# A change to a kernel

A Trainium2 kernel in raw Bass. Each change is traced through the code before it is run; then its result is given, and at the end why.

## The inputs

From the reference program:

~~~python
D_MODEL = 1024
BATCH = 1
SEQ = 256
DEPTH = 1
HEAD_DIM = 64
MOBA_HEADS = 8
MOBA_BLOCK = 256
MOBA_TOPK = 3
MOBA_Q_CHUNK = 16
SWA_Q_HEADS = 8
SWA_KV_HEADS = 2
SWA_WINDOW = 128
MEM_LEN = 256
XATTN_HEADS = 4
XATTN_HEAD_DIM = 128
N_GROUPS = 4
EXPERTS_PER_GROUP = 8
EXPERT_TOPK = 2
D_EXPERT = 256
RMS_EPS = 1e-6
NEG = -1e30
MOBA_WIDTH = MOBA_HEADS * HEAD_DIM
SWA_Q_WIDTH = SWA_Q_HEADS * HEAD_DIM
SWA_KV_WIDTH = SWA_KV_HEADS * HEAD_DIM
IN_SPLITS = (MOBA_WIDTH, MOBA_WIDTH, MOBA_WIDTH,
             SWA_Q_WIDTH, SWA_KV_WIDTH, SWA_KV_WIDTH,
             D_MODEL, D_MODEL)
IN_WIDTH = sum(IN_SPLITS)
kernel_name = "hybrid_moba_swa_gated_hiermoe"
_drawn_inputs = setup_inputs
def setup_inputs(seed: int = 0) -> dict:
    key = jax.random.key(seed)
    ks = jax.random.split(key, 24)
    L, D = DEPTH, D_MODEL
    f32 = jnp.float32
    nrm = lambda k, shape, fan_in: jax.random.normal(k, shape, f32) * (fan_in ** -0.5)
    gain = lambda k, shape: 1.0 + 0.02 * jax.random.normal(k, shape, f32)
    return {
        "x": jax.random.normal(ks[0], (BATCH, SEQ, D), f32),
        "mem": jax.random.normal(ks[1], (BATCH, MEM_LEN, D), f32),
        "mix_norm_g": gain(ks[2], (L, D)),
        "w_in": nrm(ks[3], (L, D, IN_WIDTH), D),
        "moba_out_w": nrm(ks[4], (L, MOBA_WIDTH, D), MOBA_WIDTH),
        "swa_out_w": nrm(ks[5], (L, SWA_Q_WIDTH, D), SWA_Q_WIDTH),
        "swa_sinks": 0.5 * jax.random.normal(ks[6], (L, SWA_Q_HEADS), f32),
        "mix_out_w": nrm(ks[7], (L, D, D), D),
        "xattn_norm_g": gain(ks[8], (L, D)),
        "mem_norm_g": gain(ks[9], (L, D)),
        "xattn_wq": nrm(ks[10], (L, D, XATTN_HEADS * XATTN_HEAD_DIM), D),
        "xattn_wkv": nrm(ks[11], (L, D, 2 * XATTN_HEADS * XATTN_HEAD_DIM), D),
        "xattn_wo": nrm(ks[12], (L, XATTN_HEADS * XATTN_HEAD_DIM, D), XATTN_HEADS * XATTN_HEAD_DIM),
        "ffn_norm_g": gain(ks[13], (L, D)),
        "router_group_w": nrm(ks[14], (L, D, N_GROUPS), D),
        "router_group_b": 0.01 * jax.random.normal(ks[15], (L, N_GROUPS), f32),
        "router_expert_w": nrm(ks[16], (L, D, N_GROUPS * EXPERTS_PER_GROUP), D),
        "router_expert_b": 0.01 * jax.random.normal(ks[17], (L, N_GROUPS * EXPERTS_PER_GROUP), f32),
        "expert_w_gate": nrm(ks[18], (L, N_GROUPS, EXPERTS_PER_GROUP, D, D_EXPERT), D),
        "expert_w_up": nrm(ks[19], (L, N_GROUPS, EXPERTS_PER_GROUP, D, D_EXPERT), D),
        "expert_w_down": nrm(ks[20], (L, N_GROUPS, EXPERTS_PER_GROUP, D_EXPERT, D), D_EXPERT),
        "final_norm_g": gain(ks[21], (D,)),
    }
def setup_inputs(seed=0):
    import zlib
    import numpy as np
    out = dict(_drawn_inputs(seed))
    spreads = {}
    factors = {'xattn_norm_g': 8.0,
     'mem_norm_g': 8.0,
     'router_group_b': 200.0,
     'router_expert_b': 42.488,
     'final_norm_g': 20.814,
     'ffn_norm_g': 8.0}
    for name, (base, spread) in spreads.items():
        noise = np.random.default_rng([zlib.crc32(name.encode()), seed]).standard_normal(out[name].shape)
        drawn = base * np.exp(spread * noise) if base else spread * noise
        out[name] = __import__('jax').numpy.asarray(drawn.astype(out[name].dtype))
    for name, factor in factors.items():
        out[name] = (out[name] * factor).astype(out[name].dtype)
    return out
~~~

## The kernel

This version passes the check below. Parts that the changes do not touch are left out, as marked.

~~~python
from contextlib import ExitStack
import concourse.bass as bass
from concourse import mybir
P = 128
def hybrid_layer(nc, x, mem, mix_norm_g, w_in, moba_out_w, swa_out_w, swa_sinks, mix_out_w, xattn_norm_g,
                 mem_norm_g, xattn_wq, xattn_wkv, xattn_wo, ffn_norm_g, router_group_w, router_group_b,
                 router_expert_w, router_expert_b, expert_w_gate, expert_w_up, expert_w_down,
                 final_norm_g, out):
    F32, F32R = mybir.dt.float32, mybir.dt.float32r
    I32, U32 = mybir.dt.int32, mybir.dt.uint32
    ALU, ACT, AX = mybir.AluOpType, mybir.ActivationFunctionType, mybir.AxisListType
    T, D = x.shape[1], x.shape[2]
    TT, KD = T // P, D // P
    HD, HEADS, WINDOW = 64, 8, 128
    PAIRS = HEADS // 2
    XH = 4
    XSCALE = float(P) ** -0.5
    NG, EPG = expert_w_gate.shape[1], expert_w_gate.shape[2]
    NE, FE = NG * EPG, expert_w_gate.shape[4]
    KF = FE // P
    WIN = 32
    QE = P // WIN
    QUADS = NE // QE
    ROUNDS = T // WIN
    EPS, NEG, BIG = 1e-6, -1e30, -3e38
    UNLISTED = 1000
    CW = 256
    HK = 4
    SK = T + WINDOW
# ... lines 30 to 52 left out
    NC, NH = len(kinds), len(halves)
    at = {k: kinds.index(k) for k in kinds}
# ... lines 55 to 58 left out
            return sum(ON_DVE.get(k, 0) for k in kinds[:c + 1])
        return sum(k not in ON_DVE for k in kinds[:c + 1])
    NW, NS = 3, 3
# ... lines 62 to 70 stand in the diff
        s = slot_of_chunk(i)
        nth = sum(slot_of_chunk(n) == s for n in range(i))
# ... lines 73 to 76 left out
    RUN = 4
# ... lines 78 to 82 left out
    with ctx:
        place = [(nc.sbuf_base + 63) // 64 * 64]
        def region(nbytes):
            place[0] += nbytes
            assert place[0] <= nc.sbuf_usable_end
            return place[0] - nbytes
        def sb(name, shape, dt, offset=None):
            n = 4
            for s in shape[1:]:
# ... lines 92 to 166 stand in the diff
        g_idx, e_idx = small("g_idx", [P, TT, 8], U32), small("e_idx", [P, TT, 8], U32)
        g_idf, e_idf = small("g_idf", [P, TT, 8]), small("e_idf", [P, TT, 8])
# ... lines 169 to 205 stand in the diff
        ACC = ((PO[0], PJ[1]), (PO[1], PT[1]))
        HID_T, SEL_T = PT[0][:, 0:KF * P], SC[1][:, 0:T]
        NT_BANKS = (PT[0], PT[1], SC[0], SC[1])
        NT_BANKS3 = (SC[0], SC[1], PT[1], PO[1])
# ... lines 210 to 216 left out
        c_ident, c_ones, c_misc, c_gain, c_sink_ps, c_sink = (
            sem(n) for n in ("c_ident", "c_ones", "c_misc", "c_gain", "c_sink_ps", "c_sink"))
        c_gain_ps = sem("c_gain_ps")
        hi_done, lo_done, half_done, ev_act, ev_dve = (
            sem(n) for n in ("hi_done", "lo_done", "half_done", "ev_act", "ev_dve"))
        sq_done, ms_done, rs_done, xn_done, x0n_done = (
            sem(n) for n in ("sq_done", "ms_done", "rs_done", "xn_done", "x0n_done"))
        nt_ps, nt_hi, nt_lo = (sem(n) for n in ("nt_ps", "nt_hi", "nt_lo"))
        s_ps, s_bias, s_max, s_exp, s_inv, s_norm, pt_ps, pt_sb, pv_ps, mix_hi, mix_lo = (
            sem(n) for n in ("s_ps", "s_bias", "s_max", "s_exp", "s_inv", "s_norm", "pt_ps", "pt_sb", "pv_ps",
                             "mix_hi", "mix_lo"))
        sig_done, mg_part, mg_sum, mg_hi, mg_lo = (
            sem(n) for n in ("sig_done", "mg_part", "mg_sum", "mg_hi", "mg_lo"))
        xscale_set = sem("xscale_set")
        xs_ps, xs_max, xs_exp, xs_inv, xs_norm, xpt_ps, xpt_act, xpt_dve, xpv_ps, ox_hi, ox_lo = (
            sem(n) for n in ("xs_ps", "xs_max", "xs_exp", "xs_inv", "xs_norm", "xpt_ps", "xpt_act", "xpt_dve",
                             "xpv_ps", "ox_hi", "ox_lo"))
        h3_act, h3_dve, r_ew, r_weight, r_posm, r_slots, w_step, logits_ps = (
# ... lines 235 to 237 left out
        sel_made, gather_ps, moe_x_sb, selT_ps, selT_sb, chunk_used, silu_done, hid_done = (
            sem(n) for n in ("sel_made", "gather_ps", "moe_x_sb", "selT_ps", "selT_sb", "chunk_used",
                             "silu_done", "hid_done"))
        hidT_ps, hidT_sb, y_act, y_dve, y0_ps = (
            sem(n) for n in ("hidT_ps", "hidT_sb", "y_act", "y_dve", "y0_ps"))
# ... lines 243 to 247 left out
        MEM_NORM, X2_NORM, X3_NORM = 1, 2, 3
        V1 = last["vx"]
        def sq_count(n, t):
            return 2 * n + t + 1 if n in (0, MEM_NORM) else 4 + 4 * (n - X2_NORM) + 3 + t
# ... lines 252 to 254 left out
        UNITS = 2 * PAIRS
# ... lines 256 to 260 left out
        def _(sp):
# ... lines 262 to 269 left out
            def load_experts(i, body):
                q, c = divmod(i, MOE_CHUNKS)
                s, e0 = slot_of_chunk(i), (body * BODY_QUADS + q) * QE
                if c < GU_CHUNKS:
                    kh, e = divmod(c, QE)
                    dst = slots[s][:].rearrange("p (j n) -> p j n", j=2)
                    sp.dma_start(dst[:, 0:1], wg_v[kh, :, bass.ds(e0 + e, 1), :]).then_inc(moe_in[s], 16)
                    sp.dma_start(dst[:, 1:2], wu_v[kh, :, bass.ds(e0 + e, 1), :]).then_inc(moe_in[s], 16)
                else:
                    kt, pair = divmod(c - GU_CHUNKS, 2)
                    dst = slots[s][:].rearrange("p (e d) -> p e d", e=2)
                    for i in range(2):
                        sp.dma_start(dst[:, i:i + 1], wd_v[kt, :, bass.ds(e0 + 2 * pair + i, 1), :])\
                            .then_inc(moe_in[s], 16)
            for g in range(NW):
                load_half(g)
            sp.dma_start(gains_moe[:], ffn_norm_g[0].rearrange("(h p r) -> p h r", p=P, r=RUN)).then_inc(gm_in, 16)
            sp.dma_start(mem_raw[:], mem[0].rearrange("(t p) d -> p t d", p=P)).then_inc(mem_in, 16)
            sp.dma_start(wr[:, :, 0:NG], router_group_w[0].rearrange("(k p) n -> p k n", p=P)).then_inc(wr_in, 16)
            sp.dma_start(wr[:, :, NG:NG + NE], router_expert_w[0].rearrange("(k p) n -> p k n", p=P))\
                .then_inc(wr_in, 16)
            prefetched = 0
            for g in range(NW, NH):
                load_half(g)
# ... lines 294 to 327 stand in the diff
            sp.wait_ge(trips_set, 1)
            total = sp.value_load(trips[0:1, 0:1], min_val=BODIES, max_val=BODIES * ROUNDS)
            with sp.Fori(1, total) as body:
                for i in range(BODY_CHUNKS):
                    sp.wait_ge(chunk_used, body * BODY_CHUNKS + previous_user(i) + 1)
                    load_experts(i, body % BODIES)
            sp.wait_ge(sel_made, total * (2 * BODY_QUADS))
# ... lines 335 to 343 left out
        def _(pool):
# ... lines 345 to 351 left out
            for kind in range(2):
                pool.iota(dist[:, kind, 0:P], [[1, P]], base=0, channel_multiplier=-1,
                          allow_small_or_imprecise_dtypes=True).then_inc(c_misc, 1)
                pool.iota(dist[:, kind, P:SK], [[1, T]], base=-P, channel_multiplier=-1,
                          allow_small_or_imprecise_dtypes=True).then_inc(c_misc, 1)
            pool.wait_ge(c_misc, 6)
            for kind in range(2):
                pool.affine_select(out=dist[:, kind, 0:P], in_=dist[:, kind, 0:P], compare_op=ALU.is_ge,
                                   fill=NEG, base=0, pattern=[[-1, P]], channel_multiplier=1).then_inc(c_misc, 1)
                pool.affine_select(out=dist[:, kind, P:SK], in_=dist[:, kind, P:SK], compare_op=ALU.is_ge,
                                   fill=NEG, base=P, pattern=[[-1, T]], channel_multiplier=1).then_inc(c_misc, 1)
            pool.wait_ge(c_misc, 10)
            pool.affine_select(out=dist[:, 1, P:SK], in_=dist[:, 1, P:SK], compare_op=ALU.is_gt, fill=NEG,
# ... lines 365 to 377 stand in the diff
                    pool.tensor_tensor(rnorm[:, n, t:t + 1], mean_eps[:, n, t:t + 1], mhalf[:, 0:1], ALU.pow)\
                        .then_inc(rs_done, 1)
# ... lines 380 to 382 left out
            pool.tensor_tensor(wrg[:], wr[:], gains[:, X3_NORM].unsqueeze(2).broadcast_to([P, KD, NG + NE]),
                               ALU.mult).then_inc(c_misc, 1)
            inverse_root(MEM_NORM)
            for j in range(UNITS):
                pool.wait_ge(s_inv, j + 1)
                for tt in range(TT):
                    cols = slice(0, P) if tt == 0 else slice(P, SK)
                    for hh in range(2):
                        i = 2 * tt + hh
                        pool.tensor_scalar(scores[:, j % 2, hh, cols], scores[:, j % 2, hh, cols],
                                           rinv[:, j % 2, i:i + 1], 1.0, ALU.mult, ALU.mult).then_inc(s_norm, 1)
            inverse_root(X2_NORM)
            for h in range(XH):
                pool.wait_ge(xs_inv, h + 1)
# ... lines 397 to 404 stand in the diff
                nonlocal written
                op.then_inc(w_step, 1)
                written += 1
                pool.wait_ge(w_step, written)
            pool.wait_ge(r_ew, 1)
            for t in range(TT):
                pool.tensor_scalar(wfirst[:, t], iota_e[:], e_idf[:, t, 0:1], ew[:, 0, t:t + 1], ALU.is_equal,
                                   ALU.mult).then_inc(w_step, 1)
# ... lines 413 to 418 left out
        def _(act):
# ... lines 420 to 423 left out
            act.dma_start(br[:, 0:NG], router_group_b).then_inc(small_in, 16)
            act.dma_start(br[:, NG:NG + NE], router_expert_b).then_inc(small_in, 16)
            def squares(n, src, t, half, junk=xn):
                cols = slice(half * 512, (half + 1) * 512)
                act.activation(junk[:, t, cols], src, ACT.Square, scale=float(D) ** -0.5,
                               accum_out=mean_sq[:, n, t, half:half + 1]).then_inc(sq_done, 1)
            def whole_squares(n, rows, t):
# ... lines 431 to 442 stand in the diff
                    k = 2 * u + i
                    op = act.activation(hi[:, k], NT_BANKS[u][:, i * T:(i + 1) * T], ACT.Copy,
                                        scale=gains[:, n, k:k + 1])
                op.then_inc(nt_hi, 1)
            def split_hi(g):
                if g >= NH:
                    return
# ... lines 450 to 456 stand in the diff
                act.wait_ge(half_done, 2 * c + 2)
                if k == "qa":
                    op = act.activation(qa[:, 2 * i:2 * i + 2], two, ACT.Copy, scale=float(HD) ** -0.5)
# ... lines 460 to 465 left out
                elif k == "kvb":
                    for g in range(2):
                        for half in range(2):
                            act.activation(kb2[half * HD:(half + 1) * HD, g], src[g * HD:(g + 1) * HD, 0:T], ACT.Copy)
# ... lines 470 to 476 stand in the diff
                elif k == "qx":
                    op = act.activation(qx[:, 2 * i:2 * i + 2], two, ACT.Copy)
# ... lines 479 to 576 left out
            def xexponentials(h):
                act.wait_ge(xs_max, 2 * h + 2)
                for tt in range(TT):
                    act.activation(xprob[:, h, tt], XS_BANKS[h][:, tt * T:(tt + 1) * T], ACT.Exp,
                                   scale=xscale[:, tt:tt + 1], bias=xnmax[:, h, tt:tt + 1],
                                   accum_out=xsum[:, h, tt:tt + 1]).then_inc(xs_exp, 1)
# ... lines 583 to 592 left out
            for h in range(XH):
                if h % 2 == 0:
                    act.wait_ge(xpt_ps, h + 1)
                    if h:
                        act.wait_ge(xpv_ps, h - 1)
                    act.activation(xpT[:, 0], PT[0][:], ACT.Copy).then_inc(xpt_act, 1)
                if h:
                    ox_out_hi(h - 1)
            ox_out_hi(XH - 1)
            split_hi(2 * V1 + 4)
# ... lines 603 to 609 stand in the diff
            for t in range(TT):
                row_squares(X3_NORM, xres, t, 0)
# ... lines 612 to 615 left out
            for t in range(TT):
                act.wait_ge(rs_done, 2 * X3_NORM + t + 1)
                for h in range(2):
                    half = slice(h * (D // 2), (h + 1) * (D // 2))
                    if KH == 2:
                        src = xres[:, t, half].rearrange("p (q r) -> p r q", r=RUN)
                        dst = xg[:, t, half].rearrange("p (r q) -> p r q", r=RUN)
                    else:
                        runs = slice(h * (RUN // 2), (h + 1) * (RUN // 2))
                        src = xres[:, t].rearrange("p (q r) -> p r q", r=RUN)[:, runs]
# ... lines 626 to 628 left out
            for t in range(TT):
                act.activation(g_exp[:, t], g_log[:, t, 0:NG], ACT.Exp, bias=g_neg[:, t:t + 1],
                               accum_out=g_sum[:, t:t + 1]).then_inc(r_exp, 1)
# ... lines 632 to 634 left out
            total = act.value_load(trips[0:1, 0:1], min_val=BODIES, max_val=BODIES * ROUNDS)
            with act.Fori(0, total) as body:
# ... lines 637 to 648 stand in the diff
                    squares(4, ACC[t][half][:], t, half, fin_rows)
# ... lines 650 to 656 stand in the diff
            def means(n, t):
                dve.wait_ge(sq_done, sq_count(n, t))
                dve.tensor_scalar(mean_eps[:, n, t:t + 1], mean_sq[:, n, t, 0:1], mean_sq[:, n, t, 1:2], EPS,
# ... lines 660 to 673 left out
                op.then_inc(nt_lo, 1)
            def split_lo(g):
# ... lines 676 to 682 stand in the diff
                dve.wait_ge(s_ps, j + 1)
                if j >= 2:
                    dve.wait_ge(pt_ps, j - 1)
                for hh in range(2):
                    h = 2 * (j % PAIRS) + hh
                    dve.scalar_tensor_tensor(out=scores[:, b, hh], in0=dist[:, int(swa)], scalar=2.0 ** -(h + 1),
                                             in1=SC[hh][:, 0:SK], op0=ALU.mult, op1=ALU.add).then_inc(s_bias, 1)
# ... lines 690 to 728 left out
            dve.tensor_copy(sinks[:], PO[1][:, 0:HEADS]).then_inc(c_sink, 1)
            dve.tensor_scalar(nsinks[:], PO[1][:, 0:HEADS], -1.0, None, ALU.mult).then_inc(c_gain, 1)
            dve.tensor_copy(br_all[:], PO[1][:, HEADS:HEADS + NG + NE]).then_inc(c_gain, 1)
            dve.wait_ge(c_sink, 1)
            dve.wait_ge(c_gain, 3)
            for c in range(FIRST_UNDER):
                split_lo(2 * c + 2)
# ... lines 736 to 742 stand in the diff
                    bias_and_max(i)
                split_lo(2 * c + 2)
# ... lines 745 to 821 left out
            for h in range(XH):
                if h % 2:
                    dve.wait_ge(xpt_ps, h + 1)
                    if h > 1:
                        dve.wait_ge(xpv_ps, h - 1)
                    dve.tensor_copy(xpT[:, 1], PT[1][:]).then_inc(xpt_dve, 1)
# ... lines 828 to 830 left out
            ox_out_lo(XH - 1)
            split_lo(2 * V1 + 4)
# ... lines 833 to 839 stand in the diff
                dve.wait_ge(half_done, 2 * c + half + 1)
                add_residual((PT if half else PJ)[c % 2], m * CW)
# ... lines 842 to 847 left out
            def mark(ts, op):
                op.then_inc(r_step, 1)
                steps[0] += 1
                for t in ts:
                    done[t] = steps[0]
            def after(ts):
                dve.wait_ge(r_step, max(done[t] for t in ts))
            both_tiles = range(TT)
# ... lines 856 to 908 left out
                                  iota_s, ALU.is_equal).then_inc(sel_made, 1)
            one_hots(slice(0, QE))
# ... lines 911 to 918 stand in the diff
            dve.tensor_scalar(trips[:], nover[:], float(BODIES), float(BODIES), ALU.mult, ALU.add).then_inc(trips_set, 1)
            dve.wait_ge(r_exp, 2 * TT)
# ... lines 921 to 923 left out
            mark(both_tiles, dve.reciprocal(ew[:, 0], den[:]))
            after(both_tiles)
            dve.tensor_tensor(ew[:, 1], ew[:, 0], e2[:], ALU.mult).then_inc(r_ew, 1)
            dve.wait_ge(c_gain, 3)
            dve.wait_ge(gm_in, 16)
            dve.wait_ge(trips_set, 1)
            total = dve.value_load(trips[0:1, 0:1], min_val=BODIES, max_val=BODIES * ROUNDS)
            with dve.Fori(0, total) as body:
                for q in range(BODY_QUADS):
                    n = body * BODY_QUADS + q
# ... lines 934 to 961 stand in the diff
            for t in range(TT):
                dve.wait_ge(rs_done, 2 * 4 + t + 1)
                dve.scalar_tensor_tensor(out=fin_rows[:, t, 512:], in0=ACC[t][1][:], scalar=rnorm[:, 4, t:t + 1],
                                         in1=fin_g[:, 512:], op0=ALU.mult, op1=ALU.mult).then_inc(fin_dve, 1)
        @block.tensor
        def _(pe):
# ... lines 968 to 990 left out
            def half_chunk(g, hi, lo, ready=None, before=0, tiles=1):
                c, h = divmod(g, 2)
                kind, b = kinds[c], g % NS
                own = kind in ("merge", "xo")
# ... lines 995 to 1001 left out
                opens, closes = own or h == 0, own or h == 1
                for k in range(HK):
# ... lines 1004 to 1010 stand in the diff
                        start, stop = opens and k == 0 and j == 0, closes and k == HK - 1
                        if kind in ("va", "vx", "mix", "xo"):
# ... lines 1013 to 1020 left out
            def pair_scores(j):
# ... lines 1022 to 1026 left out
                for tt in range(TT):
                    for hh in range(2):
                        rows = slice(hh * HD, (hh + 1) * HD)
# ... lines 1030 to 1140 left out
            half_chunk(X + 3, oxT_hi, oxT_lo)
            transpose_residual(NT_BANKS3, 2, evac_count(NC - 1) - 1)
# ... lines 1143 to 1149 stand in the diff
            logits((0, 1))
            transpose_residual(NT_BANKS3, 3, evac_count(NC - 1))
# ... lines 1152 to 1157 left out
            def copy_residual(half):
                for t in range(TT):
                    op = pe.matmul(ACC[t][half][:], ident[:], xres[:, t, half * 512:(half + 1) * 512], start=True,
# ... lines 1161 to 1167 stand in the diff
            pe.matmul(LISTED[:, NE:2 * NE], ones_r[:], both[:, 0], start=False, stop=True, skip_group_check=True)\
                .then_inc(pos_ps, 1)
            pe.matmul(COUNTS[:, 0:NE], ones_r[:], both[:, 0], start=True, stop=False)
            pe.matmul(COUNTS[:, 0:NE], ones_r[:], both[:, 1], start=False, stop=True).then_inc(pos_ps, 1)
# ... lines 1172 to 1187 left out
            with pe.Fori(0, total) as body:
                for q in range(BODY_QUADS):
                    n = body * BODY_QUADS + q
                    for k in range(KD):
# ... lines 1192 to 1198 left out
                                pe.wait_ge(moe_in[slot_of_chunk(i)], landed(i, body))
                        for e in range(QE):
# ... lines 1201 to 1213 stand in the diff
                    for k in range(KF):
                        op = pe.transpose(HID_T[:, k * P:(k + 1) * P], hid[:, k * P:(k + 1) * P], ident[:])
# ... lines 1216 to 1220 left out
                    def down(half, kt):
# ... lines 1222 to 1226 left out
                            if half == 1 and e % 2 == 1:
                                op.then_inc(chunk_used, 1)
# ... lines 1229 to 1235 stand in the diff
                    down(0, 0)
                    pe.wait_ge(selT_sb, n + 1)
# ... lines 1238 to 1241 left out
                    pe.wait_ge(y_act, n + 1)
# ... lines 1243 to 1264 left out
    for i, (shape, dtype) in enumerate(_OUTS):
# ... lines 1266 to 1271 left out
~~~

## The check

Each version is built for the chip and then run in the instruction-level simulator with its race detector on. The run must end, and the outputs must be finite and agree with the reference within bounds. A version can fail by a data race, a semaphore race, a deadlock, NaN or inf, wrong values, a read of memory that it has not written, or a refusal by the build. The simulator fills memory that was never written with NaN and refuses most reads of bytes that still belong to an earlier tile. The race detector takes semaphore waits and drains, with what follows from them, as order. Queue order serves between TensorE's matmuls and transposes, except in the row-tile case below; on another engine it does not order a compute instruction's write after an earlier compute instruction's read, whatever the distance. It also counts as data races, when nothing orders them, two engines on one PSUM bank and 32-partition quadrant, reads included; two matmuls from different row tiles of one tiling mode into one bank and quadrant; and two Pool instructions in which different Q7 cores both read or both write the same 16 partitions, the cores being counted from each operand's start partition. A wait on an engine's compute instruction covers its earlier compute instructions. Most reads of SBUF or PSUM bytes last written under another tensor's name are refused, padding included.

## Change 1, to the kernel above

~~~diff
--- before.py
+++ after.py
@@ -62,9 +62,9 @@
     GU_CHUNKS, MOE_CHUNKS = KD, KD + KF * 2
     BODY_QUADS = 4
     BODIES, BODY_CHUNKS = QUADS // BODY_QUADS, BODY_QUADS * MOE_CHUNKS
-    SLOTS = 22
+    SLOTS = 24
     def slot_of_chunk(i):
-        return i % SLOTS if i < 2 * SLOTS else i - 2 * SLOTS + 9
+        return i % SLOTS
     def loads_of_slot(s):
         return sum(slot_of_chunk(i) == s for i in range(BODY_CHUNKS))
     def landed(i, body):
@@ -92,75 +92,86 @@
                 n *= s
             offset = region((n + 31) // 32 * 32) if offset is None else offset
             return nc.alloc_sbuf_tensor_at(name, shape, dt, offset=offset)
-        slot_at = [region(8192) for _ in range(11)]
-        mem_raw = sb("mem_raw", [P, TT, D], F32, slot_at[8])
-        mixT_hi = sb("mixT_hi", [P, 2 * PAIRS, T], F32R, slot_at[9])
-        mixT_lo = sb("mixT_lo", [P, 2 * PAIRS, T], F32R, slot_at[10])
+        slot_at = [region(8192) for _ in range(8)]
+        mem_at = region(8192)
+        mem_raw = sb("mem_raw", [P, TT, D], F32, mem_at)
+        kb2 = sb("kb2", [P, 2, T], F32, mem_at)
+        vb = sb("vb", [P, TT, P], F32, mem_at + 2048)
+        probT = sb("probT", [P, 2, SK], F32, mem_at + 3072)
+        r3 = region(16384)
+        gates = sb("gates", [P, 2 * KD, T], F32, r3)
+        wr = sb("wr", [P, KD, NG + NE], F32, r3)
+        mix_at = region(16384)
+        mixT_hi = sb("mixT_hi", [P, 2 * PAIRS, T], F32R, mix_at)
+        mixT_lo = sb("mixT_lo", [P, 2 * PAIRS, T], F32R, mix_at + 8192)
+        h2T_hi = sb("h2T_hi", [P, KD, T], F32R, mix_at)
+        h2T_lo = sb("h2T_lo", [P, KD, T], F32R, mix_at + 8192)
+        r2 = region(16384)
+        qa = sb("qa", [P, PAIRS, T], F32, r2)
+        ka = sb("ka", [P, PAIRS, T], F32, r2 + 4096)
+        va = sb("va", [P, TT, HEADS * HD], F32, r2 + 8192)
+        qb = sb("qb", [P, PAIRS, T], F32, r2 + 12288)
+        memT_hi = sb("memT_hi", [P, KD, T], F32R, r2)
+        memT_lo = sb("memT_lo", [P, KD, T], F32R, r2 + 8192)
+        sc_at = region(8192)
+        scores = sb("scores", [P, 2, 2, SK], F32, sc_at)
+        g_rows = sb("g_rows", [4 * KD, P], F32, sc_at)
+        xprob = sb("xprob", [P, XH, TT, T], F32, sc_at)
         w_at = region(NW * HK * CW * 4)
         w_raw = sb("w_raw", [P, NW, HK, CW], F32, w_at)
-        w_hi = sb("w_hi", [P, NS, HK, CW], F32R)
-        w_lo = sb("w_lo", [P, NS, HK, CW], F32R)
-        xres_at = region(8192)
-        xres = sb("xres", [P, TT, D], F32, xres_at)
-        xn_at = region(8192)
-        xn = sb("xn", [P, TT, D], F32, xn_at)
-        xg = sb("xg", [P, TT, D], F32, xn_at)
+        spare_at = region(4096)
+        ring_at = [region(8192) for _ in range(NS)]
+        w_hi = [sb(f"w_hi{b}", [P, HK, CW], F32R, a) for b, a in enumerate(ring_at)]
+        w_lo = [sb(f"w_lo{b}", [P, HK, CW], F32R, a + 4096) for b, a in enumerate(ring_at)]
         r1 = region(16384)
         hT_hi = sb("hT_hi", [P, KD, T], F32R, r1)
         hT_lo = sb("hT_lo", [P, KD, T], F32R, r1 + 8192)
         mgT_hi = sb("mgT_hi", [P, KD, T], F32R, r1)
         mgT_lo = sb("mgT_lo", [P, KD, T], F32R, r1 + 8192)
-        h2T_hi = sb("h2T_hi", [P, KD, T], F32R, slot_at[9])
-        h2T_lo = sb("h2T_lo", [P, KD, T], F32R, slot_at[10])
         oxT_hi = sb("oxT_hi", [P, XH, T], F32R, r1)
         oxT_lo = sb("oxT_lo", [P, XH, T], F32R, r1 + 8192)
-        r2 = region(16384 + 2048 + 1024)
-        r3 = region(16384)
-        slot_at += [r2, r2 + 8192, r3, r3 + 8192]
-        slot_at += [w_at + 4096 + n * 8192 for n in range(4)] + [r1]
-        qa = sb("qa", [P, PAIRS, T], F32, r2)
-        ka = sb("ka", [P, PAIRS, T], F32, r2 + 4096)
-        va = sb("va", [P, TT, HEADS * HD], F32, r2 + 8192)
-        qb = sb("qb", [P, PAIRS, T], F32, r2 + 12288)
-        kb2 = sb("kb2", [P, 2, T], F32, r2 + 16384)
-        vb = sb("vb", [P, TT, P], F32, r2 + 18432)
-        memT_hi = sb("memT_hi", [P, KD, T], F32R, r2)
-        memT_lo = sb("memT_lo", [P, KD, T], F32R, r2 + 8192)
-        gates = sb("gates", [P, 2 * KD, T], F32, r3)
-        qx = sb("qx", [P, XH, T], F32, r3)
-        kx = sb("kx", [P, XH, T], F32, r3 + 4096)
-        vx = sb("vx", [P, TT, XH * P], F32, r3 + 8192)
-        xpT = sb("xpT", [P, 2, 2 * T], F32, r3 + 12288)
-        sc_at = region(6144 + 3072)
-        scores = sb("scores", [P, 2, 2, SK], F32, sc_at)
-        probT = sb("probT", [P, 2, SK], F32, sc_at + 6144)
-        g_rows = sb("g_rows", [4 * KD, P], F32, sc_at)
-        xprob = sb("xprob", [P, XH, TT, T], F32, sc_at)
-        h3T = sb("h3T", [P, KD, T], F32, sc_at)
-        ones_r = sb("ones_r", [P, P], F32R, sc_at + 8192)
-        below_r = sb("below_r", [P, P], F32R, sc_at + 8192 + 512)
-        slot_at += [sc_at, xres_at]
+        xpT = sb("xpT", [P, 2, 2 * T], F32, r1 + 4096)
+        h3T = [sb(f"h3T{u}", [P, 2, T], F32, r1 + (4096, 6144, 12288, 14336)[u]) for u in range(4)]
+        xres_at = region(8192)
+        xres = sb("xres", [P, TT, D], F32, xres_at)
+        slot_at += [mem_at, r3, r3 + 8192, mix_at, mix_at + 8192, r2, r2 + 8192, sc_at, w_at, w_at + 8192, *ring_at,
+                    r1, r1 + 8192, xres_at]
         slots = [sb(f"moe_slot{s}", [P, 2048], F32, a) for s, a in enumerate(slot_at)]
-        assert len(slots) == SLOTS
-        moe_x = sb("moe_x", [P, KD, P], F32, r1 + 8192)
-        sel = sb("sel", [P, TT, QE, WIN], F32, r1 + 12288)
-        selw = sb("selw", [P, TT, QE, WIN], F32, r1 + 13312)
-        junk3 = [sb(f"junk3{half}", [P, TT, 512], F32, r1 + (8192, 12288)[1 - half]) for half in range(2)]
-        selwT = sb("selwT", [P, T], F32, r1 + 14336)
-        silu_g = sb("silu_g", [P, FE], F32, r1 + 15360)
-        hid = sb("hid", [P, FE], F32, r2 + 16384)
-        hidT = sb("hidT", [P, KF, P], F32, r2 + 17408)
-        fin_g = sb("fin_g", [P, D], F32, slot_at[8])
+        assert len(slots) == SLOTS and spare_at == w_at + 12288
+        xn_at = region(8192)
+        xn = sb("xn", [P, TT, D], F32, xn_at)
+        qx = sb("qx", [P, XH, T], F32, xn_at)
+        kx = sb("kx", [P, XH, T], F32, xn_at + 4096)
+        xg = sb("xg", [P, TT, D], F32, xn_at)
+        own = region(6272)
+        moe_x = sb("moe_x", [P, 4, P], F32, own)
+        y0_sb = sb("y0_sb", [P, 512], F32, own)
+        y1_sb = sb("y1_sb", [P, 512], F32, own + 2048)
+        hid = sb("hid", [P, FE], F32, own + 2048)
+        hidT = sb("hidT", [P, KF, P], F32, own + 2048)
+        selwT = sb("selwT", [P, T], F32, own + 4096)
+        sel = sb("sel", [P, TT, QE, WIN], F32, own + 5120)
+        dist = sb("dist", [P, 2, SK], F32, own)
+        vx = sb("vx", [P, TT, XH * P], F32, own)
+        ones = sb("ones", [P, P], F32, own + 3072)
+        below = sb("below", [P, P], F32, own + 3584)
+        ones_r = sb("ones_r", [P, P], F32R, own + 4096)
+        below_r = sb("below_r", [P, P], F32R, own + 4608)
+        wrg = sb("wrg", [P, KD, NG + NE], F32, own + 5120)
         fin_rows = sb("fin_rows", [P, TT, D], F32, slot_at[0])
-        rt = w_at
-        def small(name, shape, dt=F32):
-            nonlocal rt
-            n = 4
-            for s in shape[1:]:
-                n *= s
-            rt += (n + 31) // 32 * 32
-            assert rt <= w_at + HK * CW * 4
-            return nc.alloc_sbuf_tensor_at(name, shape, dt, offset=rt - (n + 31) // 32 * 32)
+        fin_half = sb("fin_half", [P, TT, 512], F32, slot_at[1])
+        fin_g = sb("fin_g", [P, D], F32, slot_at[2])
+        def packed(at, end):
+            def tile(name, shape, dt=F32):
+                nonlocal at
+                n = 4
+                for s in shape[1:]:
+                    n *= s
+                at += (n + 31) // 32 * 32
+                assert at <= end
+                return nc.alloc_sbuf_tensor_at(name, shape, dt, offset=at - (n + 31) // 32 * 32)
+            return tile
+        small = packed(own, own + 2048)
         logit = small("logit", [P, TT, NE])
         g_log = small("g_log", [P, TT, 8])
         g_top, e_top = small("g_top", [P, TT, 8]), small("e_top", [P, TT, 8])
@@ -169,37 +180,32 @@
         g_exp, g_sum, g_neg = small("g_exp", [P, TT, 4]), small("g_sum", [P, TT]), small("g_neg", [P, TT])
         other, e_log = small("other", [P, TT, NG]), small("e_log", [P, TT, NG, EPG])
         e_neg, e2 = small("e_neg", [P, TT]), small("e2", [P, TT])
+        picked, both = small("picked", [P, TT, 2, NE]), small("both", [P, TT, NE], F32R)
+        small = packed(own + 2048, own + 4096)
         den, ew = small("den", [P, TT]), small("ew", [P, 2, TT])
-        picked, both = small("picked", [P, TT, 2, NE]), small("both", [P, TT, NE], F32R)
-        wfirst, wboth = small("wfirst", [P, TT, NE]), small("wboth", [P, TT, NE])
-        posm = small("posm", [P, TT, NE])
+        wfirst = small("wfirst", [P, TT, NE])
         cmax, over, nover = small("cmax", [P, 1]), small("over", [P, 8]), small("nover", [P, 1])
-        trips = small("trips", [P, 1], I32)
+        wboth, posm = sb("wboth", [P, TT, NE], F32), sb("posm", [P, TT, NE], F32)
+        trips = sb("trips", [P, 1], I32)
         ident = sb("ident", [P, P], F32)
-        below = sb("below", [P, P], F32)
-        ones = sb("ones", [P, P], F32)
-        gains = sb("gains", [P, 4, KD], F32)
         gains_moe = sb("gains_moe", [P, KH, RUN], F32)
-        dist_at = region(2 * SK * 4 + KD * (NG + NE) * 4)
-        dist = sb("dist", [P, 2, SK], F32, dist_at)
-        wr = sb("wr", [P, KD, NG + NE], F32, r3)
-        wrg = sb("wrg", [P, KD, NG + NE], F32, dist_at + 2 * SK * 4)
-        y_sb = sb("y_sb", [P, D], F32, dist_at)
-        br, br_all = sb("br", [1, NG + NE], F32), sb("br_all", [P, NG + NE], F32)
-        sink_row = sb("sink_row", [1, HEADS], F32)
-        sinks, nsinks = sb("sinks", [P, HEADS], F32), sb("nsinks", [P, HEADS], F32)
+        br_all = sb("br_all", [P, NG + NE], F32)
         iota_e = sb("iota_e", [P, NE], F32)
-        iota_rw = sb("iota_rw", [P, ROUNDS], F32)
         iota_place = sb("iota_place", [P, WIN], F32)
         mean_sq = sb("mean_sq", [P, 4 + 1, TT, 2], F32)
         mean_eps, rnorm = (sb(n, [P, 4 + 1, TT], F32) for n in ("mean_eps", "rnorm"))
-        xscale = sb("xscale", [P, TT], F32)
         mhalf = sb("mhalf", [P, TT], F32)
-        nmax = sb("nmax", [P, 2, 2, 2], F32)
-        rsum, rinv = sb("rsum", [P, 2, 4], F32), sb("rinv", [P, 2, 4], F32)
-        sink_arg, sink_exp = sb("sink_arg", [P, 2, 4], F32), sb("sink_exp", [P, 2, 4], F32)
-        xmax, xnmax = sb("xmax", [P, XH, TT], F32), sb("xnmax", [P, XH, TT], F32)
-        xsum, xinv = sb("xsum", [P, XH, TT], F32), sb("xinv", [P, XH, TT], F32)
+        br = sb("br", [1, NG + NE], F32, mix_at)
+        sink_row = sb("sink_row", [1, HEADS], F32, mix_at + 256)
+        early = packed(spare_at, spare_at + 4096)
+        gains = early("gains", [P, 4, KD])
+        sinks, nsinks = early("sinks", [P, HEADS]), early("nsinks", [P, HEADS])
+        xscale = early("xscale", [P, TT])
+        nmax = early("nmax", [P, 2, 2, 2])
+        rsum, rinv = early("rsum", [P, 2, 4]), early("rinv", [P, 2, 4])
+        sink_arg, sink_exp = early("sink_arg", [P, 2, 4]), early("sink_exp", [P, 2, 4])
+        xmax, xnmax = early("xmax", [P, XH, TT]), early("xnmax", [P, XH, TT])
+        xsum, xinv = early("xsum", [P, XH, TT]), early("xinv", [P, XH, TT])
         PJ, SC, PT, PO = ([ctx.enter_context(nc.psum_tensor(f"{n}{i}", [P, 512], F32)) for i in range(2)]
                           for n in ("proj", "score", "probt", "attno"))
         LOGIT, LISTED, COUNTS = SC[0], SC[1], PT[0]
@@ -294,34 +300,33 @@
                 if g >= 12 and g % 3 == 0 and prefetched < 8:
                     load_experts(prefetched, 0)
                     prefetched += 1
-                if prefetched == 8 and g > 2 * at["kx"] + 1:
-                    sp.wait_ge(xn_done, 1 + TT)
+                if g == 2 * at["merge"] + 2:
+                    sp.wait_ge(pv_ps, UNITS)
                     load_experts(8, 0)
-                    prefetched = 9
+                if g in (2 * at["kx"] + 4, 2 * at["kx"] + 6):
+                    sp.wait_ge(mg_lo, 4)
+                    load_experts(9 + (g - 2 * at["kx"] - 4) // 2, 0)
                 if g in (2 * V1 + 3, 2 * V1 + 4):
                     sp.wait_ge(half_done, 2 * last["qx"] + 2)
-                    load_experts(prefetched, 0)
-                    prefetched += 1
-            assert prefetched == 11
+                    load_experts(11 + g - 2 * V1 - 3, 0)
+            assert prefetched == 8
             sp.wait_ge(half_done, 2 * V1 + 2)
-            load_experts(11, 0)
-            load_experts(12, 0)
-            sp.wait_ge(xs_ps, XH)
             load_experts(13, 0)
-            sp.wait_ge(xpv_ps, XH)
             load_experts(14, 0)
+            sp.wait_ge(xpt_ps, XH)
+            load_experts(15, 0)
             sp.wait_ge(lo_done, NH)
-            load_experts(15, 0)
-            sp.wait_ge(half_done, NH - 1)
             load_experts(16, 0)
-            sp.wait_ge(half_done, NH)
-            for i in range(17, 20):
-                load_experts(i, 0)
+            load_experts(17, 0)
+            for b in range(NS):
+                sp.wait_ge(half_done, NH - NS + b + 1)
+                load_experts(18 + b, 0)
             sp.wait_ge(logits_ps, 1)
-            load_experts(20, 0)
+            load_experts(21, 0)
+            load_experts(22, 0)
             sp.wait_ge(xg_done, 2 * TT)
             sp.wait_ge(res_copied, 1)
-            load_experts(21, 0)
+            load_experts(23, 0)
             for i in range(SLOTS, BODY_CHUNKS):
                 sp.wait_ge(chunk_used, previous_user(i) + 1)
                 load_experts(i, 0)
@@ -365,13 +370,14 @@
                                base=WINDOW - P, pattern=[[1, T]], channel_multiplier=-1).then_inc(c_misc, 1)
             pool.iota(iota_e[:], [[1, NE]], base=0, channel_multiplier=0,
                       allow_small_or_imprecise_dtypes=True).then_inc(c_misc, 1)
-            pool.iota(iota_rw[:], [[WIN, ROUNDS]], base=UNLISTED, channel_multiplier=0,
-                      allow_small_or_imprecise_dtypes=True).then_inc(c_misc, 1)
             pool.iota(iota_place[:], [[1, WIN]], base=UNLISTED, channel_multiplier=0,
                       allow_small_or_imprecise_dtypes=True).then_inc(c_misc, 1)
             pool.wait_ge(c_ones, 1)
             pool.affine_select(out=below[:], in_=ones[:], compare_op=ALU.is_gt, fill=0.0, base=0,
                                pattern=[[1, P]], channel_multiplier=-1).then_inc(c_misc, 1)
+            pool.wait_ge(c_misc, 14)
+            pool.tensor_copy(ones_r[:], ones[:]).then_inc(c_misc, 1)
+            pool.tensor_copy(below_r[:], below[:]).then_inc(c_misc, 1)
             def inverse_root(n):
                 for t in range(TT):
                     pool.wait_ge(ms_done, 2 * n + t + 1)
@@ -397,8 +403,6 @@
                 for tt in range(TT):
                     pool.tensor_scalar(xprob[:, h, tt], xprob[:, h, tt], xinv[:, h, tt:tt + 1], 1.0,
                                        ALU.mult, ALU.mult).then_inc(xs_norm, 1)
-            pool.tensor_copy(ones_r[:], ones[:]).then_inc(c_misc, 1)
-            pool.tensor_copy(below_r[:], below[:]).then_inc(c_misc, 1)
             inverse_root(X3_NORM)
             written = 0
             def then(op):
@@ -431,12 +435,9 @@
                 act.activation(xn[:, t], rows[:, t], ACT.Square, scale=float(D) ** -0.5,
                                accum_out=mean_sq[:, n, t, 0:1]).then_inc(sq_done, 1)
             def row_squares(n, rows, t, half):
-                src = rows[:, t, half * 512:(half + 1) * 512]
-                if n == X3_NORM:
-                    act.activation(junk3[half][:, t], src, ACT.Square, scale=float(D) ** -0.5,
-                                   accum_out=mean_sq[:, n, t, half:half + 1]).then_inc(sq_done, 1)
-                else:
-                    squares(n, src, t, half)
+                act.activation(PO[0][:], rows[:, t, half * 512:(half + 1) * 512], ACT.Square, scale=float(D) ** -0.5,
+                               accum_out=mean_sq[:, n, t, half:half + 1]).then_inc(sq_done, 1)
+                act.wait_ge(sq_done, 5 + 4 * (n - X2_NORM) + 2 * half + t)
             def unit_hi(n, hi, u):
                 act.wait_ge(nt_ps, 4 * n + u + 1)
                 for i in range(2):
@@ -450,7 +451,7 @@
                 act.wait_ge(w_in_sem[g % NW], 16 * (g // NW + 1))
                 if g >= NS:
                     act.wait_ge(half_done, g - NS + 1)
-                act.activation(w_hi[:, g % NS], w_raw[:, g % NW], ACT.Copy).then_inc(hi_done, 1)
+                act.activation(w_hi[g % NS][:], w_raw[:, g % NW], ACT.Copy).then_inc(hi_done, 1)
             def evacuate(c):
                 k, i, src = kinds[c], kinds[:c].count(kinds[c]), PJ[c % 2]
                 two = src[:].rearrange("p (a n) -> p a n", a=2)
@@ -470,7 +471,7 @@
                     op = act.activation(vb[:], src[:, T:2 * T].rearrange("p (t d) -> p t d", t=TT), ACT.Copy)
                 elif k == "gate":
                     if i == 0:
-                        act.wait_ge(c_misc, 16)
+                        act.wait_ge(c_misc, 17)
                     op = act.activation(gates[:, 2 * i:2 * i + 2], two, ACT.Copy)
                 elif k == "kx":
                     op = act.activation(kx[:, 2 * i:2 * i + 2], two, ACT.Copy)
@@ -603,7 +604,7 @@
             split_hi(2 * V1 + 5)
             def h3_out(u):
                 act.wait_ge(nt_ps, 4 * X3_NORM + u + 1)
-                act.activation(h3T[:, 2 * u:2 * u + 2], NT_BANKS3[u][:].rearrange("p (k q) -> p k q", k=2),
+                act.activation(h3T[u][:], NT_BANKS3[u][:].rearrange("p (k q) -> p k q", k=2),
                                ACT.Copy).then_inc(h3_act, 1)
             h3_out(0)
             act.wait_ge(ev_dve, evac_count(NC - 1) - 2)
@@ -637,12 +638,12 @@
                 for q in range(BODY_QUADS):
                     n = body * BODY_QUADS + q
                     act.wait_ge(chunk_used, n * MOE_CHUNKS + GU_CHUNKS)
-                    act.activation(silu_g[:], PJ[0][:, 0:FE], ACT.Silu).then_inc(silu_done, 1)
+                    act.activation(hid[:], PJ[0][:, 0:FE], ACT.Silu).then_inc(silu_done, 1)
                     act.wait_ge(hidT_ps, n + 1)
                     act.activation(hidT[:], HID_T.rearrange("p (k s) -> p k s", k=KF), ACT.Copy)\
                         .then_inc(hidT_sb, 1)
                     act.wait_ge(y0_ps, n + 1)
-                    act.activation(y_sb[:, 0:512], SC[0][:], ACT.Copy).then_inc(y_act, 1)
+                    act.activation(y0_sb[:], SC[0][:], ACT.Copy).then_inc(y_act, 1)
             for half in range(2):
                 for t in range(TT):
                     act.wait_ge(back_ps[t][half], total * BODY_QUADS)
@@ -650,7 +651,7 @@
             for t in range(TT):
                 act.wait_ge(fin_xg, t + 1)
                 act.wait_ge(rs_done, 2 * 4 + t + 1)
-                act.activation(fin_rows[:, t, 0:512], moe_x[:, 4 * t:4 * t + 4].rearrange("p k s -> p (k s)"), ACT.Copy,
+                act.activation(fin_rows[:, t, 0:512], fin_half[:, t], ACT.Copy,
                                scale=rnorm[:, 4, t:t + 1]).then_inc(fin_act, 1)
         @block.vector
         def _(dve):
@@ -676,7 +677,7 @@
                 if g >= NH:
                     return
                 dve.wait_ge(hi_done, g + 1)
-                dve.tensor_tensor(w_lo[:, g % NS], w_raw[:, g % NW], w_hi[:, g % NS].bitcast(F32), ALU.subtract)\
+                dve.tensor_tensor(w_lo[g % NS][:], w_raw[:, g % NW], w_hi[g % NS][:].bitcast(F32), ALU.subtract)\
                     .then_inc(lo_done, 1)
             def bias_and_max(j):
                 b, swa = j % 2, j >= PAIRS
@@ -736,7 +737,7 @@
                 split_lo(2 * c + 3)
                 if c == 1:
                     normalise(MEM_NORM, mem_raw)
-            dve.wait_ge(c_misc, 16)
+            dve.wait_ge(c_misc, 17)
             for i in range(STEPS):
                 c = FIRST_UNDER + i
                 if i < UNITS:
@@ -833,7 +834,7 @@
             split_lo(2 * V1 + 5)
             def h3_out(u):
                 dve.wait_ge(nt_ps, 4 * X3_NORM + u + 1)
-                dve.tensor_copy(h3T[:, 2 * u:2 * u + 2], NT_BANKS3[u][:].rearrange("p (k q) -> p k q", k=2))\
+                dve.tensor_copy(h3T[u][:], NT_BANKS3[u][:].rearrange("p (k q) -> p k q", k=2))\
                     .then_inc(h3_dve, 1)
             for m in range(4):
                 c, half = at["xo"] + m // 2, m % 2
@@ -911,8 +912,8 @@
             dve.wait_ge(pos_ps, 2)
             mark(both_tiles, dve.tensor_reduce(cmax[:], COUNTS[:, 0:NE], axis=AX.X, op=ALU.max))
             after(both_tiles)
-            mark(both_tiles, dve.tensor_scalar(over[:, 0:ROUNDS - 1], iota_rw[:, 1:ROUNDS], cmax[:], float(UNLISTED),
-                                               ALU.subtract, ALU.is_lt))
+            mark(both_tiles, dve.tensor_scalar(over[:, 0:ROUNDS - 1], iota_e[:, 1:ROUNDS], float(WIN), cmax[:],
+                                               ALU.mult, ALU.is_lt))
             after(both_tiles)
             mark(both_tiles, dve.tensor_reduce(nover[:], over[:, 0:ROUNDS - 1], axis=AX.X, op=ALU.add))
             after(both_tiles)
@@ -934,28 +935,28 @@
                     experts = bass.ds((body % BODIES) * (BODY_QUADS * QE) + q * QE, QE)
                     for half in range(2):
                         dve.wait_ge(gather_ps, n * 2 + half + 1)
-                        dve.tensor_tensor(moe_x[:, half * 4:half * 4 + 4],
+                        dve.tensor_tensor(moe_x[:],
                                           SC[half][:].rearrange("p (k s) -> p k s", k=4),
                                           gains_moe[:, half].unsqueeze(2)
                                           .broadcast_to([P, 4, P]), ALU.mult).then_inc(moe_x_sb, 1)
                     dve.wait_ge(r_weight, TT)
-                    dve.tensor_tensor(selw[:], sel[:], wboth[:, :, experts].unsqueeze(3)
+                    dve.tensor_tensor(sel[:], sel[:], wboth[:, :, experts].unsqueeze(3)
                                       .broadcast_to([P, TT, QE, WIN]), ALU.mult).then_inc(sel_made, 1)
                     dve.tensor_scalar(posm[:, :, experts], posm[:, :, experts], -float(WIN), None, ALU.add)\
                         .then_inc(slots_moved, 1)
                     dve.wait_ge(slots_moved, n + 1)
                     dve.wait_ge(silu_done, n + 1)
-                    dve.tensor_tensor(hid[:], silu_g[:], PJ[0][:, FE:2 * FE], ALU.mult).then_inc(hid_done, 1)
+                    dve.tensor_tensor(hid[:], hid[:], PJ[0][:, FE:2 * FE], ALU.mult).then_inc(hid_done, 1)
                     dve.wait_ge(selT_ps, n + 1)
                     dve.tensor_copy(selwT[:], SEL_T).then_inc(selT_sb, 1)
                     next_body = (body + (q + 1) // BODY_QUADS) % BODIES
                     one_hots(bass.ds(next_body * (BODY_QUADS * QE) + (q + 1) % BODY_QUADS * QE, QE))
                     dve.wait_ge(chunk_used, n * MOE_CHUNKS + MOE_CHUNKS)
-                    dve.tensor_copy(y_sb[:, 512:], SC[1][:]).then_inc(y_dve, 1)
+                    dve.tensor_copy(y1_sb[:], SC[1][:]).then_inc(y_dve, 1)
             dve.wait_ge(fin_in, 16)
             for t in range(TT):
                 dve.wait_ge(sq_done, sq_count(X3_NORM, TT - 1) + t + 1)
-                dve.tensor_tensor(moe_x[:, 4 * t:4 * t + 4].rearrange("p k s -> p (k s)"), ACC[t][0][:],
+                dve.tensor_tensor(fin_half[:, t], ACC[t][0][:],
                                   fin_g[:, 0:512], ALU.mult).then_inc(fin_xg, 1)
             for t in range(TT):
                 means(4, t)
@@ -1004,7 +1005,7 @@
                     if ready is not None and k % tiles == 0:
                         pe.wait_ge(ready, before + (k0 + k) // tiles + 1)
                     for j in range(2):
-                        W = (w_hi[:, b, k], w_lo[:, b, k])
+                        W = (w_hi[b][:, k], w_lo[b][:, k])
                         wcol = [w[:, j * P:(j + 1) * P] for w in W]
                         X = (hi[:, k0 + k], lo[:, k0 + k])
                         xcol = [v[:, j * P:(j + 1) * P] for v in X]
@@ -1143,7 +1144,7 @@
             def logits(ks):
                 for k in ks:
                     for t in range(TT):
-                        op = pe.matmul(LOGIT[:, t * 64:t * 64 + NG + NE], h3T[:, k, t * P:(t + 1) * P], wrg[:, k],
+                        op = pe.matmul(LOGIT[:, t * 64:t * 64 + NG + NE], h3T[k // 2][:, k % 2, t * P:(t + 1) * P], wrg[:, k],
                                        start=k == 0 and t == 0, stop=k == KD - 1, skip_group_check=True)
                 return op
             pe.wait_ge(h3_act, 1)
@@ -1161,7 +1162,7 @@
                                    stop=True)
                 return op
             copy_residual(0)
-            pe.wait_ge(c_misc, 18)
+            pe.wait_ge(c_misc, 17)
             pe.wait_ge(r_mask, 1)
             flat = both[:].rearrange("p t e -> p (t e)")
             pe.matmul(LISTED[:, 0:2 * NE], below_r[:], flat, start=True, stop=False, skip_group_check=True)
@@ -1201,13 +1202,13 @@
                             s = slot_of_chunk(q * MOE_CHUNKS + kh * QE + e)
                             both_w = slots[s][:].rearrange("p (j r f) -> p r j f", j=2, r=RUN)
                             op = pe.matmul(PJ[0][e * WIN:(e + 1) * WIN, :].rearrange("p (j f) -> p j f", j=2),
-                                           moe_x[:, k, e * WIN:(e + 1) * WIN], both_w[:, r],
+                                           moe_x[:, k % 4, e * WIN:(e + 1) * WIN], both_w[:, r],
                                            start=k == 0, stop=k == KD - 1)
                             if r == RUN - 1:
                                 op.then_inc(chunk_used, 1)
                     pe.wait_ge(sel_made, n * 2 + 2)
                     for t in range(TT):
-                        op = pe.transpose(SEL_T[:, t * P:(t + 1) * P], selw[:, t].rearrange("p e s -> p (e s)"),
+                        op = pe.transpose(SEL_T[:, t * P:(t + 1) * P], sel[:, t].rearrange("p e s -> p (e s)"),
                                           ident[:])
                     op.then_inc(selT_ps, 1)
                     pe.wait_ge(hid_done, n + 1)
@@ -1229,7 +1230,7 @@
                         return op
                     def back_to_tokens(t, half):
                         pe.matmul(ACC[t][half][:], selwT[:, t * P:(t + 1) * P],
-                                  y_sb[:, half * 512:(half + 1) * 512], start=False, stop=True,
+                                  (y0_sb, y1_sb)[half][:], start=False, stop=True,
                                   skip_group_check=True).then_inc(back_ps[t][half], 1)
                     pe.wait_ge(hidT_sb, n + 1)
                     down_loaded(0)
~~~

### Trace

1. Hunks in order.
   - `SLOTS` goes to 24 and `slot_of_chunk` becomes `i % SLOTS`.
   - The SBUF map is redrawn. `own` (6272 bytes) now holds `moe_x`, `y0_sb`, `y1_sb`, `hid`, `hidT`, `selwT`, `sel`, `dist`, `vx`, `ones`, `below`, `ones_r`, `below_r`, `wrg` and the router's `small` tiles. `spare_at` holds the attention statistics.
   - The SP prefetch waits are rewritten.
   - Pool loses `iota_rw`, and its `ones_r`/`below_r` copies move early. `c_misc` thresholds become 17.
   - `row_squares` writes its junk to `PO[0]`.
   - `w_hi`, `w_lo` and `h3T` become lists.
   - ACT Silu writes `hid`, and y goes to `y0_sb` and `y1_sb`.
   - `over` is computed from `iota_e`.
   - DVE uses a four-block `moe_x` and multiplies `sel` and `hid` in place. The tail uses `fin_half`.
   - PE indexes follow these names.

2. Slot count. `slot_at` starts with 8 regions. The added list is `mem_at`, two in `r3`, two in `mix`, two in `r2`, `sc_at`, two in `w_at`, three rings, two in `r1` and `xres_at`, which is 16. The total is 24, so the assertion holds. `w_at + 12288` equals `spare_at` because `w_raw` takes 3*4*256*4 = 12288 bytes.

3. Space.
   - In KiB the regions are 64+8+16+16+16+8+12+4+24+16+8+8 = 200, or 204800 bytes. `own` brings it to 211072.
   - The remaining fresh tiles are `wboth` 256, `posm` 256, `trips` 32, `ident` 512, `gains_moe` 32, `br_all` 160, `iota_e` 128, `iota_place` 128, `mean_sq` 96, `mean_eps` 64, `rnorm` 64 and `mhalf` 32, in all 1760.
   - The sum is 212832 against about 208 KiB, the usable figure in the Trainium skill's SBUF page. That leaves about nothing, and alignment of the base may take up to 63. It fits if the base sits at the start; the base value itself is not printed.

4. `c_misc`. The old final wait was 18 and the old middle wait 16, with the two `_r` copies last. Dropping `iota_rw` makes the total 17, now all issued before `wrg` is finished. The new `pool.wait_ge(c_misc, 14)` stands after `below`: 18 - 2 copies - 1 `wrg` - 1 iota = 14. The count agrees, and the copies read finished data. `dist` ends at `own+3072`, where `ones` begins, and `wrg` occupies `own+5120` to `own+6272`, so these early tiles are disjoint.

5. `over`. Before: (1000 + 32i - cmax) < 1000. After: 32i < cmax, from `iota_e[:, 1:ROUNDS]` times 32. Integers this small are exact in fp32. The values are the same, and `[P,1]` `cmax` is a legal scalar.

6. In-place `sel`. For n=0 one_hots gives `sel_made` 1. The multiply stands after `dve.wait_ge(gather_ps, n * 2 + half + 1)` with half=1, so the gather's reads are finished. The next `one_hots` is after `dve.wait_ge(selT_ps, n + 1)`, so the transposes have read `sel`. PE waits `n * 2 + 2`, which is initial 1 plus the multiply. The in-place form holds.

7. `hid`, `hidT` and `y1_sb` share `own+2048`. Within a trip, ACT writes `hid`, DVE waits `silu_done` and rewrites it, PE waits `hid_done` and transposes, and ACT waits `hidT_ps` before `hidT`. DVE then waits for all of the trip's `chunk_used` before `y1_sb`. Each step inside the trip has a wait, and each name is written before it is read.

8. `moe_x` is now 4*128*4 = 2048 bytes, `own` to `own+2048`. Question: may DVE write the second half while PE still reads the first? DVE waits only `gather_ps`. If both gathers precede the gate matmuls, the write for k=4..7 meets reads of `moe_x[:, k % 4, ...]` for k=0..3. The place of the second gather is in left-out PE lines, so this stays open.

9. The same 2048 bytes belong to the first group, `small = packed(own, own + 2048)`. Offsets: `logit` 256, `g_log`, `g_top`, `e_top`, `g_idx`, `e_idx`, `g_idf` at 64 each reach 640, so `e_idf` is at `own+640` to `own+704`. Block 1 of `moe_x` covers it. Who still reads `e_idf` when the expert loop starts?
   - Pool does: `pool.wait_ge(r_ew, 1)`, then for t = 0 and 1 `pool.tensor_scalar(wfirst[:, t], iota_e[:], e_idf[:, t, 0:1], ew[:, 0, t:t + 1], ...)`.
   - DVE increments `r_ew` with its last router instruction. It then waits `c_gain` 3, `gm_in` 16 and `trips_set` 1, enters the loop, waits `gather_ps` 1 and writes `moe_x[:]`.

10. Test for an order between those two. `c_gain` comes from the start of the kernel, `gm_in` from a load, and `trips_set` from DVE itself. `gather_ps` comes from PE, whose gather needs `sel` and `xg`. `sel` was made by DVE and `xg` by other work, neither depending on Pool's weights. The wait that does cover Pool, `dve.wait_ge(r_weight, TT)`, stands after both `moe_x` writes. It used to suffice, since `moe_x` was in `r1` and the small tiles in `w_at`. Nothing printed orders Pool's read of `e_idf` before DVE's write. A PE wait in left-out lines 1172 to 1187 could do so, but no printed consumer there needs `r_weight`.

11. A second case of the same kind. The other group starts at `own+2048`: `den` 32, `ew` 32, `wfirst` 256. `hid` covers `own+2048` to `own+3072`. ACT's first `act.activation(hid[:], PJ[0][:, 0:FE], ACT.Silu)` waits only `chunk_used` 8. The gate matmuls need `moe_x_sb`, which DVE issues before its `r_weight` wait. Pool's reads of `ew` and read/write of `wfirst` are thus also unordered against Silu. Pool might be finished in time, but elapsed time gives no order.

12. Remaining places.
   - `row_squares` writes fp32 to `PO[0]`, legal for ScalarE, and waits on its own `sq_done`: 5 + 4*(n-2) + 2*half + t matches the issue order of half then t, with counts 5..8 for n=2.
   - Chunks 16 and 17 cover `w_raw` and `spare_at` after `lo_done` NH, which is after the residual attention statistics.
   - `y0_sb` over `moe_x` needs the next gather to follow `back_to_tokens(t, 0)`; that order is in unprinted lines.
   - `fin_half` and `fin_rows` are in different slots.

13. Weighing. The space is tight but adds up, and counts and values agree. The firm fault is the reuse of router bytes: DVE's first `moe_x` write against Pool's read of `e_idf`, with the `r_weight` wait placed too late. Silu into `hid` over `ew` and `wfirst` has the same gap, and the halved `moe_x` may add another. The race detector should report a data race at the first expert trip, before any value comparison.

Verdict before the run: it fails with a data race (chance of passing: 12 in 100).

### Result

The version failed with a data race.

~~~text
PsumBankConflict: PSUM bank conflict (core 0): PE WRITE(attno0) and the earlier Activation WRITE(attno0) both use PSUM bank 6, partitions 0-31, and nothing orders them: the earlier instruction is Activation instruction #222 and engine PE is only synchronized with Activation instructions through #220.
Prior Instruction I-1474 : ACT Activation wait:S[sq_done]>=11 out=[dt.float32@attno0_set:[[512, 128], [1, 512]], dt.float32@mean_sq_163_set+15:[[20, 128], [1, 1]]] in=[dt.float32@xres_86_set+1536:[[2048, 128], [1, 512]], 0, 0.03125, 0] func=ActivationFunctionType.Square  update:S[sq_done]++1
Current Instruction I-4305 :  PE Matmult out=[dt.float32@attno0_set:[[512, 128], [1, 512]]] in=[dt.float32@xres_86_set:[[2048, 128], [1, 512]], dt.float32@ident_158_set:[[128, 128], [1, 128]]] start_tensor_calc=True stop_tensor_calc=True tile_size=(128, 128) tile_position=(0, 0) 
~~~

## Trying a fix

The message pairs PE instruction I-4305, a matmul of `xres` by `ident` into `attno0`, with ACT instruction #222 (I-1474), a Square of `xres` at offset 1536. The second is `row_squares(X3_NORM, xres, 1, 1)`, whose junk the change moved to `PO[0]`; the first is `copy_residual(0)`, since `ACC[0][0]` is `PO[0]`. PE knows ACT only through #220. The wait for 11 belongs to the Square; its completion makes `sq_done` 12, which is `sq_count(X3_NORM, TT - 1)` = 4 + 4 + 3 + 1. PE must wait for that count before the copy, the first later accumulator use of the bank. A missing wait over reused space is also printed at `moe_x` and `hid`, as steps 9 to 11 found: `r_weight` must precede DVE's first `moe_x` write.

~~~diff
--- before.py
+++ after.py
@@ -928,4 +928,5 @@
             dve.wait_ge(c_gain, 3)
             dve.wait_ge(gm_in, 16)
+            dve.wait_ge(r_weight, TT)
             dve.wait_ge(trips_set, 1)
             total = dve.value_load(trips[0:1, 0:1], min_val=BODIES, max_val=BODIES * ROUNDS)
@@ -1162,4 +1163,5 @@
                                    stop=True)
                 return op
+            pe.wait_ge(sq_done, sq_count(X3_NORM, TT - 1))
             copy_residual(0)
             pe.wait_ge(c_misc, 17)
~~~

The count 12 is reached only when the last Square into `PO[0]` has completed, and those Squares need no later PE work, so no cycle appears. The early `r_weight` wait orders Pool's reads before `moe_x` and, through `moe_x_sb` and `chunk_used`, before Silu. No bytes are added. What remains is the halved `moe_x` and `y0_sb` over it, whose order rests on left-out PE lines; either may show a race that the first fault hid. Chance of passing: 62 in 100.

The patched version passed the check.

The run confirms the repair as a whole, in the simulator but not on a chip. The `sq_done` wait cures the collision. No run tested the `r_weight` wait alone; it gives up the overlap of Pool's weights with DVE's first `moe_x` writes and makes the in-loop wait redundant. "`r_weight` must precede DVE's first `moe_x` write" is too strong: moving `e_idf`, `ew` and `wfirst` off the bytes of `moe_x` and `hid` would also end those overlaps.

## Why change 1 failed

The deciding rule comes from the message and from the Trainium skill's PSUM page: two engines on one bank and quadrant at once collide. ACT's own `act.wait_ge(sq_done, ...)` orders ACT only.

Before the change the junk went to `junk3` in SBUF, and PE only shared a read of `xres` with the squares, so the lack of a PE wait was harmless.

By that page, a collision on the chip lets the run end, with error 1004, and the colliding ScalarE write is mostly dropped. By the code, a late square could also overwrite the residual seed. That is not run.

For the second hazard the rule is that a compute instruction's write over reused bytes needs a wait that covers their last read by another engine, or a wait or an explicit drain that covers their last read by an earlier compute instruction of the same non-TensorE engine. Before the change `moe_x` and the router tiles had separate bytes, so the late `r_weight` wait sufficed.

The trace in hindsight. The predicted outcome was reached by a wrong cause. Step 12 met the right line but asked only whether `PO[0]` was legal and ACT's waits in order. It never set it against `ACC[0][0]`.

Step 13 is false in "should report a data race at the first expert trip": the report names `copy_residual(0)`, ahead of that loop.

The second fault, steps 9 to 11, recounts correctly: `e_idf` at `own+640`, `hid` over `ew` and `wfirst`. The failing run stopped earlier, so no run showed it by itself.

Step 10 also missed a DVE hazard. The last router instruction reads `e2`, at `own+1120` in the bytes of `moe_x`. In the failing version no printed wait covers that read before DVE writes `moe_x`, and for the detector DVE queue order does not order a write after an earlier read. The patched version's `r_weight` wait covers it as well, because Pool waits for `r_ew`, which that DVE instruction raises, before it computes the weights.

The passing run settles, for the checker, step 3's tight space and the `moe_x` doubts of steps 8 and 12. Steps 8, 10 and 12 leaned on left-out PE lines.

To carry over. When scratch output moves from SBUF to a PSUM bank, list every alias of that bank, here `ACC` among them, and find a wait by which the next engine to use it covers the last scratch write, and one by which the first scratch write covers the other engines' earlier use of it. The writer's own semaphore wait does not by itself order another engine.
